# A change to a kernel

A Trainium2 kernel in Tile for eight cores. Each change is traced through the code before it is run; then its result is given, and at the end why.

## The inputs

From the reference program:

~~~python
D_MODEL = 1024
BATCH = 1
SEQ = 256
DEPTH = 1
N_ATTN_HEADS = 8
HEAD_DIM = 64
ATTN_WIDTH = N_ATTN_HEADS * HEAD_DIM
ROT_DIM = HEAD_DIM // 4
ROPE_THETA = 500000.0
MOBA_BLOCK = 256
MOBA_TOP_K = 3
Q_CHUNK = 64
SSM_WIDTH = D_MODEL // 2
SSM_GROUP = 16
N_SSM_GROUPS = SSM_WIDTH // SSM_GROUP
SSM_STATE = 64
DT_MIN = 1e-3
DT_MAX = 1e-1
D_FF = 2816
CONV_WIDTH = 3
IN_WIDTH = 3 * ATTN_WIDTH + SSM_WIDTH + 2 * D_MODEL
LN_EPS = 1e-5
DEEPNORM_ALPHA = (2.0 * DEPTH) ** 0.25
DEEPNORM_BETA = (8.0 * DEPTH) ** -0.25
NEG_INF = -1e30
kernel_name = 'moba_s5_gated_hybrid_deepnorm_block'
~~~

The reference program's inputs, by name, type and shape, before any split over the cores:

~~~text
x: bfloat16 [1, 256, 1024]
w_in: bfloat16 [1, 1024, 4096]
w_attn_proj: bfloat16 [1, 512, 1024]
ssm_a_re: bfloat16 [1, 32, 64]
ssm_a_im: bfloat16 [1, 32, 64]
ssm_log_dt: bfloat16 [1, 32]
ssm_b_re: bfloat16 [1, 32, 64, 16]
ssm_b_im: bfloat16 [1, 32, 64, 16]
ssm_c_re: bfloat16 [1, 32, 16, 64]
ssm_c_im: bfloat16 [1, 32, 16, 64]
ssm_d: bfloat16 [1, 32, 16]
w_glu: bfloat16 [1, 512, 512]
w_ssm_proj: bfloat16 [1, 512, 1024]
w_out: bfloat16 [1, 1024, 1024]
ln1_g: bfloat16 [1, 1024]
ln1_b: bfloat16 [1, 1024]
w_up: bfloat16 [1, 1024, 5632]
conv_w: bfloat16 [1, 3, 5632]
conv_b: bfloat16 [1, 5632]
w_down: bfloat16 [1, 2816, 1024]
ln2_g: bfloat16 [1, 1024]
ln2_b: bfloat16 [1, 1024]
~~~

## The kernel

This version passes the check below.

~~~python
import contextlib
import math
import ml_dtypes
import numpy as np
from concourse import bass, mybir
AX = ("core_a", "core_b", "hbm")
BF = mybir.dt.bfloat16
F32 = mybir.dt.float32
I32 = mybir.dt.int32
ACT = mybir.ActivationFunctionType
ALU = mybir.AluOpType
XAX = mybir.AxisListType.X
GROUPS = [list(range(8))]
ALPHA = 2.0 ** 0.25
EPS = 1e-5
L = 4
NCH = 256 // L
NKV = L + 1 + NCH
PIECES = [(0, 8), (8, 8), (16, 6)]
TWO_PI = 2.0 * math.pi
PI_SAFE = 3.1415925
C_COS, C_SIN = 0, 64
NCF = 128
def input_shard_spec():
    return {
        "w_attn_proj": (None, None, AX),
        "w_ssm_proj": (None, None, AX),
        "w_out": (None, None, AX),
        "w_down": (None, None, AX),
        "ssm_a_re": (None, AX, None),
        "ssm_a_im": (None, AX, None),
        "ssm_log_dt": (None, AX),
        "ssm_b_re": (None, AX, None, None),
        "ssm_b_im": (None, AX, None, None),
        "ssm_c_re": (None, AX, None, None),
        "ssm_c_im": (None, AX, None, None),
        "ssm_d": (None, AX, None),
    }
def _const_tables():
    cf = np.zeros((128, NCF), np.float32)
    inv = 500000.0 ** (-np.arange(0, 16, 2, dtype=np.float32) / np.float32(16))
    ang = np.arange(256, dtype=np.float32)[:, None] * inv[None, :].astype(np.float32)
    cs = np.concatenate([np.cos(ang), np.cos(ang)], axis=1)
    sn = np.concatenate([np.sin(ang), np.sin(ang)], axis=1)
    cf[:, C_COS:C_COS + 64] = cs.reshape(2, 128, 1, 16).repeat(2, 2).transpose(1, 0, 2, 3).reshape(128, 64)
    cf[:, C_SIN:C_SIN + 64] = sn.reshape(2, 128, 1, 16).repeat(2, 2).transpose(1, 0, 2, 3).reshape(128, 64)
    cb = np.zeros((128, 512), np.float32)
    cb[:, 0:128] = np.eye(128)
    cb[:, 128:256] = np.where(np.arange(128)[None, :] > np.arange(128)[:, None], -1e30, 0.0)
    hi = np.float32(ml_dtypes.bfloat16(ALPHA))
    cb[:, 256:384] = np.eye(128) * hi
    cb[:, 384:512] = np.eye(128) * np.float32(ml_dtypes.bfloat16(ALPHA - hi))
    return cf, cb.astype(ml_dtypes.bfloat16)
def kernel(tc, ins, outs):
    nc = tc.nc
    V, S, G, T, SP = nc.vector, nc.scalar, nc.gpsimd, nc.tensor, nc.sync
    cf_np, cb_np = _const_tables()
    cf_d = nc.inline_tensor(cf_np, name="const_f32")
    cb_d = nc.inline_tensor(cb_np, name="const_bf16")
    ENG = mybir.EngineType
    with (
        tc.manual_schedule(engines={ENG.PE, ENG.DVE, ENG.Activation, ENG.Pool, ENG.SP}),
        tc.sbuf_pool(name="sb", bufs=1) as P,
        tc.psum_pool(name="pt", bufs=2) as PT,
        tc.psum_pool(name="pm", bufs=6) as PM,
        contextlib.ExitStack() as comm,
    ):
        def sb(name, shape, dt=BF):
            return P.tile(shape, dt, name=name, tag=name)
        def ptr(name, shape):
            return PT.tile(shape, BF, name=name, tag="pt")
        def pmm(name, shape=(128, 512)):
            return PM.tile(list(shape), F32, name=name, tag="pm")
        P4 = "R (p j) f -> S (R p) j f"
        PT2 = "R p f -> S p R f"
        yg = sb("yg", [128, 2, 4, 128])
        ag = sb("ag", [128, 4, 256])
        wsg = sb("wsg", [128, 8, 8], F32)
        mg = sb("mg", [128, 2, 8, 128])
        rr = sb("rr", [128, 2, 8, 128])
        sg = sb("sg", [128, 8, 2], F32)
        acts = [sb("ac%d" % t, [128, J, 256]) for t, (j0, J) in enumerate(PIECES[:2])]
        ac2 = [sb("ac2%d" % a, [128, PIECES[2][1], 128]) for a in range(2)]
        sg2 = sb("sg2", [128, 8, 4], F32)
        rr2 = sb("rr2", [128, 2, 8, 128])
        gathered = [yg, ag, wsg, mg, rr, sg, *acts, *ac2, sg2, rr2]
        def exchange(parts, behind=(), between=None):
            sent = [send(*p) for p in parts]
            for tile_ in behind:
                G.memset(tile_, 0.0)
            for n, x in enumerate(sent):
                take(x)
                if n == 0 and between is not None:
                    between()
        ones = sb("ones", [128, 512])
        V.memset(ones[:], 1.0)
        epst = sb("epst", [128, 1], F32)
        V.memset(epst[:], EPS)
        stp = sb("stp", [128, 3, NCH], F32)
        for i, v in enumerate((1.0, 4.0, 1.0)):
            V.memset(stp[:, i, :], float(L) if i == 1 else v)
        kv = sb("kv", [128, NKV], F32)
        V.tensor_tensor_scan(kv[:, 0:L + 1], stp[:, 0, 0:L + 1], stp[:, 2, 0:L + 1], -1.0, ALU.mult, ALU.add)
        V.tensor_tensor_scan(kv[:, L + 1:], stp[:, 0, :], stp[:, 1, :], -float(L), ALU.mult, ALU.add)
        warm = sb("warm", [1, 8], F32)
        xs = sb("xs", [128, 2, 1024])
        ldt = sb("ldt", [128, 2])
        are = sb("are", [128, 2])
        aim = sb("aim", [128, 2])
        bre = sb("bre", [128, 2, 2, 16])
        cri = sb("cri", [64, 2, 64])
        dsk = sb("dsk", [64, 1])
        cb = sb("cb", [128, 512])
        cf = sb("cf", [128, NCF], F32)
        SP.dma_start(out=xs[:, 0, :], in_=ins["x"][0][0:128, :])
        SP.dma_start(out=are[:], in_=ins["ssm_a_re"][0].flatten().rearrange("(t q) -> q t", q=128))
        SP.dma_start(out=xs[:, 1, :], in_=ins["x"][0][128:256, :])
        ldv = ins["ssm_log_dt"][0].rearrange("(t g) -> g t", g=2)
        S.dma_start(out=ldt[0:64, :], in_=ldv[0].partition_broadcast(64))
        S.dma_start(out=cb[:, 0:128], in_=cb_d[:, 0:128])
        S.activation(warm[:, 0:1], ones[0:1, 0:1], ACT.Exp)
        for c, nm in enumerate(("ssm_b_re", "ssm_b_im")):
            S.dma_start(out=bre[:, c], in_=ins[nm][0].rearrange("(t g) p h -> (g p) t h", g=2))
        G.dma_start(out=aim[:], in_=ins["ssm_a_im"][0].flatten().rearrange("(t q) -> q t", q=128))
        G.dma_start(out=ldt[64:128, :], in_=ldv[1].partition_broadcast(64))
        cc = comm.enter_context(tc.collective(replica_groups=GROUPS, shared_outs=[t_[:] for t_ in gathered], sems=16))
        slots = iter(cc.sems)
        def send(out, in_, pat):
            slot = next(slots)
            sizes = {"sizes": {"p": 16}} if pat is P4 else {}
            inc = cc.remote_dma_broadcast_einops(out, in_, remote_sem=slot, repeat=pat, **sizes)
            return slot, inc, out
        def take(sent):
            slot, inc, out = sent
            cc.wait_inc(slot, inc, acquire=[out])
        for c, nm in enumerate(("ssm_c_re", "ssm_c_im")):
            G.dma_start(out=cri[:, c], in_=ins[nm][0].rearrange("g h p -> (g h) p"))
        G.dma_start(out=cf[:], in_=cf_d[:, :])
        G.dma_start(out=dsk[:], in_=ins["ssm_d"][0].rearrange("g h -> (g h)").unsqueeze(1))
        G.dma_start(out=cb[:, 128:512], in_=cb_d[:, 128:512])
        kT = sb("kT", [64, L + 1, 64])
        V.memset(kT[:, 0, :], 0.0)
        wbd = sb("wbd", [128, 2, 2, L, 64])
        cpbd = sb("cpbd", [128, 2, 2, L + 1, 64])
        for w in (wbd, cpbd):
            V.memset(w[:].rearrange("p a b c d -> p (a b c d)").bitcast(F32), 0.0)
        cri2 = sb("cri2", [64, 2, 2, 64])
        G.tensor_copy(cri2[:], cri[:].unsqueeze(2).to_broadcast([64, 2, 2, 64]))
        lnb = sb("lnb", [128, 8])
        lbp = sb("lbp", [128, 8, 32])
        G.memset(lbp[:], 0.0)
        cw = sb("cw", [128, 3, 8], F32)
        V.memset(cw[:], 0.0)
        gbs = sb("gbs", [128, 2, 384])
        G.memset(gbs[:, :, 352:384], 0.0)
        gb_bc = sb("gb_bc", [128, 2, 1024])
        ub = sb("ub", [128, 3, 2, 258])
        pid = SP.partition_id()
        w_in = ins["w_in"][0]
        wqkv = sb("wqkv", [128, 8, 3, 64])
        wu = sb("wu", [128, 8, 64])
        def load_win(dst, col, n):
            SP.dma_start(out=dst, in_=w_in[:, bass.ds(pid * n + col, n)].rearrange("(q j) n -> q j n", j=8))
        load_win(wqkv[:, :, 0, :], 0, 64)
        load_win(wqkv[:, :, 1, :], 512, 64)
        load_win(wu[:], 1536, 64)
        load_win(wqkv[:, :, 2, :], 1024, 64)
        wg = sb("wg", [128, 8, 2, 128])
        for i in range(2):
            load_win(wg[:, :, i, :], 2048 + 1024 * i, 128)
        lnc = sb("lnc", [128, 1])
        cwr = sb("cwr", [8, 352])
        rows = sb("rows", [128, 2, 128])
        SP.dma_start(out=lnc[:], in_=ins["ln1_g"][0][bass.ds(pid * 128, 128)].unsqueeze(1))
        SP.dma_start(out=lnb[:], in_=ins["ln1_b"][0].rearrange("(q j) -> q j", j=8))
        for i in range(2):
            SP.dma_start(out=cwr[3 * i:3 * i + 3, :], in_=ins["conv_w"][0][:, bass.ds(pid * 352 + 2816 * i, 352)])
            SP.dma_start(out=cwr[6 + i:7 + i, :], in_=ins["conv_b"][:, bass.ds(pid * 352 + 2816 * i, 352)])
        wa = sb("wa", [128, 4, 128])
        SP.dma_start(out=wa[:], in_=ins["w_attn_proj"][0].rearrange("(q j) n -> q j n", j=4))
        wglu = sb("wglu", [128, 4, 512])
        SP.dma_start(out=wglu[:], in_=ins["w_glu"][0].rearrange("(q j) n -> q j n", j=4))
        ws = sb("ws", [128, 4, 128])
        SP.dma_start(out=ws[:], in_=ins["w_ssm_proj"][0].rearrange("(q j) n -> q j n", j=4))
        xo = sb("xo", [128, 2, 128])
        SP.dma_start(out=xo[:], in_=ins["x"][0][:, bass.ds(pid * 128, 128)].rearrange("(a p) n -> p a n", p=128))
        wout = sb("wout", [128, 8, 128])
        SP.dma_start(out=wout[:], in_=ins["w_out"][0].rearrange("(q j) n -> q j n", j=8))
        wup = sb("wup", [128, 8, 2, 352])
        def load_up(i, h):
            rows_ = slice(2 * h, 2 * h + 2)
            G.memset(wup[0:1, 2 * h:2 * h + 1, i, 0:1], 0.0)
            SP.dma_start(
                out=wup[:, rows_, i, :],
                in_=ins["w_up"][0][:, bass.ds(pid * 352 + 2816 * i, 352)].rearrange("(q j) n -> q j n", j=8)[:, rows_, :],
            )
        wdn = [sb("wdn%d" % t, [128, J, 128]) for t, (j0, J) in enumerate(PIECES)]
        wdv = ins["w_down"][0].rearrange("(r f) n -> r f n", r=8)
        ident = cb[:, 0:128]
        mask = cb[:, 128:256]
        cosv = cf[:, C_COS:C_COS + 64].rearrange("p (a i r) -> p a i r", a=2, i=2)
        sinv = cf[:, C_SIN:C_SIN + 64].rearrange("p (a i r) -> p a i r", a=2, i=2)
        pf = pmm("pf")
        def keep_clock(n):
            for _ in range(n):
                T.matmul(pf[:], lhsT=ones[:, 0:128], rhs=ones[:], start=True, stop=True)
        keep_clock(9)
        dt_t = sb("dt_t", [128, 2], F32)
        S.activation(dt_t[:], ldt[:], ACT.Exp)
        den = sb("den", [128, 4, 2], F32)
        th = sb("th", [128, 2], F32)
        ar = sb("ar", [128, 2], F32)
        V.tensor_mul(ar[:], are[:], dt_t[:])
        V.tensor_mul(th[:], aim[:], dt_t[:])
        magk = sb("magk", [128, 2, L + 1], F32)
        V.tensor_mul(magk[:], kv[:, 0:L + 1].unsqueeze(1).to_broadcast([128, 2, L + 1]), ar[:].unsqueeze(2).to_broadcast([128, 2, L + 1]))
        angt = sb("angt", [128, 2, NKV], F32)
        V.tensor_mul(angt[:], kv.unsqueeze(1).to_broadcast([128, 2, NKV]), th[:].unsqueeze(2).to_broadcast([128, 2, NKV]))
        mag = sb("mag", [128, 2, L + 1], F32)
        S.activation(mag[:], magk[:], ACT.Exp)
        S.activation(warm[:, 1:2], mag[0:1, 0, 0:1], ACT.Sin)
        d0 = sb("d0", [128, 2, 2, NCH], F32)
        for c in range(2):
            G.tensor_copy(d0[:, c], mag[:, :, L:L + 1].to_broadcast([128, 2, NCH]))
        G.memset(d0[:, :, :, 0:1], 0.0)
        qi = sb("qi", [128, 2, NKV], I32)
        V.tensor_scalar(qi[:], angt[:], 1.0 / TWO_PI, None, ALU.mult)
        V.tensor_mul(den[:, 0], are[:], are[:])
        V.tensor_mul(den[:, 1], aim[:], aim[:])
        sarg = sb("sarg", [128, 2, 2, NKV], F32)
        rr0 = sb("rr0", [128, 2, NKV], F32)
        V.scalar_tensor_tensor(rr0[:], qi[:], -TWO_PI, angt[:], ALU.mult, ALU.add)
        V.tensor_add(den[:, 2], den[:, 0], den[:, 1])
        V.tensor_scalar(sarg[:, 0], rr0[:], PI_SAFE, -PI_SAFE, ALU.min, ALU.max)
        V.reciprocal(den[:, 3], den[:, 2])
        inv = sb("inv", [128, 2, 2], F32)
        xT = sb("xT", [128, 2, 8, 128])
        xsv = xs[:].rearrange("p a (q j) -> p a j q", j=8)
        def x_transpose(a):
            ptx = ptr("pxt", [128, 8, 128])
            for j in range(8):
                T.transpose(ptx[:, j, :], xsv[:, a, j, :], ident)
            return ptx
        ptx0 = x_transpose(0)
        rr1 = sb("rr1", [128, 2, NKV], F32)
        V.scalar_tensor_tensor(rr1[:], sarg[:, 0], -1.0, sarg[:, 0], ALU.mult, ALU.max)
        V.tensor_mul(inv[:, 0], are[:], den[:, 3])
        V.tensor_scalar(sarg[:, 1], rr1[:], -1.0, math.pi / 2, ALU.mult, ALU.add)
        V.scalar_tensor_tensor(inv[:, 1], aim[:], -1.0, den[:, 3], ALU.mult, ALU.mult)
        V.tensor_copy(xT[:, 0], ptx0[:])
        ptx1 = x_transpose(1)
        sc = sb("sc", [128, 2, 2, NKV], F32)
        S.activation(sc[:], sarg[:], ACT.Sin)
        S.copy(xT[:, 1], ptx1[:])
        pct = ptr("pct", [128, 2, 64])
        for c in range(2):
            T.transpose(pct[:, c, :], cri2[:, c], cb[0:64, 0:64])
        keep_clock(3)
        cTc = sb("cTc", [128, 2, 2, 16])
        for t in range(2):
            for g2 in range(2):
                g = 2 * t + g2
                S.copy(cTc[64 * g2:64 * g2 + 64, :, t, :], pct[64 * g2:64 * g2 + 64, :, 16 * g:16 * g + 16])
        pw = sb("pw", [128, 2, 2, L + 1], F32)
        V.tensor_mul(pw[:, 0], mag[:], sc[:, 1, :, 0:L + 1])
        V.tensor_mul(pw[:, 1], mag[:], sc[:, 0, :, 0:L + 1])
        pwd = sb("pwd", [128, 2, 2, L], F32)
        V.tensor_sub(pwd[:], pw[:, :, :, 1:L + 1], pw[:, :, :, 0:L])
        pzz = sb("pzz", [128, 2, 2, 2, L], F32)
        for c in range(2):
            V.tensor_mul(pzz[:, c], pwd[:], inv[:, c].unsqueeze(1).unsqueeze(3).to_broadcast([128, 2, 2, L]))
        pz = sb("pz_", [128, 2, 2, L], F32)
        V.tensor_sub(pz[:, 0], pzz[:, 0, 0], pzz[:, 1, 1])
        V.tensor_add(pz[:, 1], pzz[:, 0, 1], pzz[:, 1, 0])
        w4 = sb("w4", [128, 4, 2, L, 16], F32)
        wk = sb("wk", [128, 2, 2, L, 16])
        sh = [128, 2, L, 16]
        def pb(c):
            return pz[:, c].unsqueeze(3).to_broadcast(sh)
        def bbc(c):
            return bre[:, c].unsqueeze(2).to_broadcast(sh)
        pq = pmm("pq", (128, 2, 2, 64))
        def qk_proj(a):
            for j in range(8):
                T.matmul(pq[:, a], lhsT=xT[:, a, j, :], rhs=wqkv[:, j, 0:2, :], start=j == 0, stop=j == 7)
        for a in range(2):
            qk_proj(a)
        qk = sb("qk", [128, 2, 2, 64])
        rot = sb("rot", [128, 2, 2, 2, 16], F32)
        pu = pmm("pu", (64, 256))
        for j in range(8):
            T.matmul(pu[:], lhsT=wu[:, j, :], rhs=xT[:, :, j, :], start=j == 0, stop=j == 7)
        uT = sb("uT", [128, 256])
        S.copy(qk[:, :, :, 16:64], pq[:, :, :, 16:64])
        G.tensor_mul(w4[:, 2], pb(0), bbc(1))
        V.tensor_mul(w4[:, 0], pb(0), bbc(0))
        V.tensor_mul(w4[:, 1], pb(1), bbc(1))
        V.tensor_mul(w4[:, 3], pb(1), bbc(0))
        V.tensor_sub(wk[:, :, 0], w4[:, 0], w4[:, 1])
        V.scalar_tensor_tensor(wk[:, :, 1], w4[:, 2], -1.0, w4[:, 3], ALU.mult, ALU.subtract)
        for t in range(2):
            for g2 in range(2):
                g = 2 * t + g2
                o_, i_ = wbd[64 * g2:64 * g2 + 64, t, :, :, 16 * g:16 * g + 16], wk[64 * g2:64 * g2 + 64, t]
                if t == 0:
                    V.tensor_copy(o_, i_)
                else:
                    S.copy(o_, i_)
        S.copy(uT[0:64, :], pu[:])
        S.copy(uT[64:128, 1:256], pu[:, 0:255])
        V.tensor_mul(rot[:, 0], pq[:, :, :, 0:16], cosv)
        V.tensor_mul(rot[:, 1], pq[:, :, :, 0:16], sinv)
        V.tensor_sub(qk[:, :, :, 0:8], rot[:, 0, :, :, 0:8], rot[:, 1, :, :, 8:16])
        V.tensor_add(qk[:, :, :, 8:16], rot[:, 1, :, :, 0:8], rot[:, 0, :, :, 8:16])
        pwt = [ptr("pwt", [128, 2, 2, 128]), PM.tile([128, 2, 2, 128], BF, name="pwt1", tag="pm")]
        wT = sb("wT", [128, 2, 2, 2, 128])
        for t in range(2):
            for c in range(2):
                for m in range(L // 2):
                    T.transpose(pwt[t][:, c, m, :], wbd[:, t, c, 2 * m:2 * m + 2, :], ident)
        V.tensor_copy(wT[:, 0], pwt[0][:])
        V.tensor_copy(wT[:, 1], pwt[1][:])
        pqt = ptr("pqt", [64, 2, 256])
        for i in range(2):
            for a in range(2):
                T.transpose(pqt[:, i, a * 128:(a + 1) * 128], qk[:, a, i, :], ident)
        qkT = sb("qkT", [64, 2, 256])
        S.copy(qkT[:], pqt[:])
        S.activation(warm[:, 2:3], sc[0:1, 0, 0, 0:1], ACT.Exp)
        dgd = sb("dgd", [64, 64])
        G.tensor_mul(dgd[:], cb[0:64, 0:64], dsk[:, 0:1].to_broadcast([64, 64]))
        cp4 = sb("cp4", [128, 4, 2, L + 1, 16], F32)
        cpc = sb("cpc", [128, 2, 2, L + 1, 16])
        shc = [128, 2, L + 1, 16]
        for n, (c, d) in enumerate(((0, 0), (1, 1), (0, 1), (1, 0))):
            G.tensor_mul(cp4[:, n], cTc[:, c].unsqueeze(2).to_broadcast(shc), pw[:, d].unsqueeze(3).to_broadcast(shc))
        G.tensor_sub(cpc[:, 0], cp4[:, 0], cp4[:, 1])
        G.tensor_add(cpc[:, 1], cp4[:, 2], cp4[:, 3])
        for t in range(2):
            for g2 in range(2):
                g = 2 * t + g2
                G.tensor_copy(cpbd[64 * g2:64 * g2 + 64, :, t, :, 16 * g:16 * g + 16], cpc[64 * g2:64 * g2 + 64, :, t])
        dgc = sb("dgc", [128, 3, 6, 128])
        def conv_diag(E, t, k):
            M = 16 * PIECES[t][1]
            E.tensor_scalar(dgc[0:M, t, k, 0:M], cb[0:M, 0:M], cw[0:M, t, k:k + 1], None, ALU.mult)
        pe = pmm("pe", (128, 2, 2, NCH))
        uTv = uT[:].rearrange("p (j s) -> p s j", s=L)
        for c in range(2):
            for t in range(2):
                for m in range(L // 2):
                    T.matmul(pe[:, c, t, :], lhsT=wT[:, t, c, m, :], rhs=uTv[:, L - 1 - 2 * m, :], start=m == 0, stop=m == L // 2 - 1)
        pS = [pmm("pS", (128, 256)) for a in range(2)]
        T.matmul(pS[0][:, 0:128], lhsT=ident, rhs=mask, start=True, stop=False)
        T.matmul(pS[0][:, 0:128], lhsT=qkT[:, 0, 0:128], rhs=qkT[:, 1, 0:128], start=False, stop=True)
        T.matmul(pS[1][:], lhsT=qkT[:, 0, 128:256], rhs=qkT[:, 1, :], start=True, stop=False)
        T.matmul(pS[1][:, 128:256], lhsT=ident, rhs=mask, start=False, stop=True)
        cos4 = sc[:, 1, :, L + 1:].unsqueeze(1).to_broadcast([128, 2, 2, NCH])
        sin4 = sc[:, 0, :, L + 1:].unsqueeze(1).to_broadcast([128, 2, 2, NCH])
        mm1 = sb("mm1", [128, 2, 2, NCH], F32)
        mm2 = sb("mm2", [128, 2, 2, NCH], F32)
        V.tensor_mul(mm1[:], pe[:], cos4)
        V.tensor_mul(mm2[:], pe[:], sin4)
        mx = sb("mx", [128, 2], F32)
        nmx = sb("nmx", [128, 2], F32)
        V.reduce_max(mx[:, 0:1], pS[0][:, 0:128], XAX)
        V.reduce_max(mx[:, 1:2], pS[1][:], XAX)
        ff = sb("ff", [128, 2, 2, NCH], F32)
        V.tensor_sub(ff[:, 0], mm1[:, 0], mm2[:, 1])
        V.tensor_scalar(nmx[:], mx[:], -0.125, None, ALU.mult)
        V.tensor_add(ff[:, 1], mm1[:, 1], mm2[:, 0])
        gg = sb("gg", [128, 2, 2, NCH], F32)
        V.tensor_tensor_scan(
            gg[:].rearrange("p a b c -> p (a b c)"), d0[:].rearrange("p a b c -> p (a b c)"),
            ff[:].rearrange("p a b c -> p (a b c)"), 0.0, ALU.mult, ALU.add,
        )
        pv = pmm("pv", (128, 2, 64))
        for a in range(2):
            for j in range(8):
                T.matmul(pv[:, a], lhsT=xT[:, a, j, :], rhs=wqkv[:, j, 2, :], start=j == 0, stop=j == 7)
        pcw = ptr("pcw", [128, 3, 8])
        for t, (j0, J) in enumerate(PIECES):
            M = 16 * J
            T.transpose(pcw[0:M, t, :], cwr[:, 16 * j0:16 * (j0 + J)], cb[0:8, 0:8])
        vt = sb("vt", [128, 2, 64])
        S.copy(vt[:], pv[:])
        S.copy(cw[:, 0:2, :], pcw[:, 0:2, :])
        S.copy(cw[0:96, 2, :], pcw[0:96, 2, :])
        for t, k in ((0, 3), (0, 4), (0, 5), (1, 3), (1, 4)):
            conv_diag(G, t, k)
        pg = [pmm("pg", (128, 256)) for i in range(2)]
        def gate_proj(i, j0=0, j1=8):
            for j in range(j0, j1):
                T.matmul(pg[i][:], lhsT=wg[:, j, i, :], rhs=xT[:, :, j, :], start=j == 0, stop=j == 7)
        pk = pmm("pk", (64, L, 64))
        for k in range(L):
            if k == 0:
                T.matmul(pk[:, 0, :], lhsT=dgd[:], rhs=cb[0:64, 0:64], start=True, stop=False)
            n = 0
            for t in range(2):
                for c in range(2):
                    T.matmul(pk[:, k, :], lhsT=wbd[:, t, c, k, :], rhs=cpbd[:, c, t, 0, :], start=n == 0 and k > 0, stop=n == 3)
                    n += 1
        gate_proj(0, 0, 8)
        pr = sb("pr", [128, 2, 256])
        sm = sb("sm", [128, 2], F32)
        S.activation(pr[:, 0, 0:128], pS[0][:, 0:128], ACT.Exp, bias=nmx[:, 0:1], scale=0.125, accum_out=sm[:, 0:1])
        S.activation(pr[:, 1, :], pS[1][:], ACT.Exp, bias=nmx[:, 1:2], scale=0.125, accum_out=sm[:, 1:2])
        S.copy(kT[:, 1:L + 1, :], pk[:])
        S.activation(warm[:, 3:4], sm[0:1, 1:2], ACT.Gelu_apprx_tanh)
        gate_proj(1, 0, 4)
        py = pmm("py", (128, L // 2, NCH))
        uTp = uTv[0:64].rearrange("p (m s) j -> p s m j", s=2)
        for s in range(2):
            T.matmul(py[:], lhsT=kT[:, 1 - s:3 - s, :], rhs=uTp[:, s], start=s == 0, stop=False)
        for s in range(2):
            T.matmul(py[:, 1, :], lhsT=kT[:, 3 - s:5 - s, :], rhs=uTp[:, s, 0, :], start=False, stop=False)
        mm3 = sb("mm3", [128, 2, 2, NCH], F32)
        mm4 = sb("mm4", [128, 2, 2, NCH], F32)
        V.tensor_mul(mm3[:], gg[:], cos4)
        V.tensor_mul(mm4[:], gg[:], sin4)
        hh = sb("hh", [128, 2, 2, NCH])
        V.tensor_add(hh[:, 0], mm3[:, 0], mm4[:, 1])
        V.tensor_sub(hh[:, 1], mm3[:, 1], mm4[:, 0])
        rs = sb("rs", [128, 2], F32)
        V.reciprocal(rs[:], sm[:])
        pn = sb("pn", [128, 2, 256])
        V.tensor_scalar(pn[:, 0, 0:128], pr[:, 0, 0:128], rs[:, 0:1], None, ALU.mult)
        V.tensor_scalar(pn[:, 1, :], pr[:, 1, :], rs[:, 1:2], None, ALU.mult)
        for m in range(L // 2):
            n = 0
            for c in range(2):
                for t in range(2):
                    n += 1
                    T.matmul(py[:, m, 1:NCH], lhsT=cpbd[:, c, t, 2 * m + 1:2 * m + 3, :], rhs=hh[:, c, t, 0:NCH - 1], start=False, stop=n == 4 and m == L // 2 - 1)
        yT = sb("yT", [64, 2, 128])
        yTv = yT[:].rearrange("p a (j m g) -> p a g m j", g=2, m=L // 2)
        for a in range(2):
            for g in range(2):
                S.activation(yTv[:, a, g], py[64 * g:64 * g + 64, :, 32 * a:32 * a + 32], ACT.Gelu_apprx_tanh)
        ppt = ptr("ppt", [128, 3, 128])
        T.transpose(ppt[:, 0, :], pn[:, 0, 0:128], ident)
        T.transpose(ppt[:, 1, :], pn[:, 1, 0:128], ident)
        T.transpose(ppt[:, 2, :], pn[:, 1, 128:256], ident)
        pnT = sb("pnT", [128, 3, 128])
        S.copy(pnT[:], ppt[:])
        pxm = PT.tile([128, 2], F32, name="pxm", tag="pt")
        for a in range(2):
            for j in range(8):
                T.matmul(pxm[:, a:a + 1], lhsT=xT[:, a, j, :], rhs=ones[:, 0:1], start=j == 0, stop=j == 7)
        lncf = sb("lncf", [128, 1], F32)
        V.tensor_copy(lncf[:], lnc[:])
        identf = sb("identf", [128, 128], F32)
        V.tensor_copy(identf[:], ident)
        cws = sb("cws", [128, 2, 3, 2], F32)
        V.reduce_sum(cws[:, 0], cw[:, :, 0:6].rearrange("p t (i k) -> p t i k", i=2), XAX)
        for t, k in ((1, 5), (2, 3), (2, 4), (2, 5)):
            conv_diag(V, t, k)
        xnm = sb("xnm", [128, 2], F32)
        xoc = sb("xoc", [128, 2, 128])
        V.tensor_scalar(xnm[:], pxm[:], -1.0 / 1024, None, ALU.mult)
        V.tensor_copy(lbp[:, :, 0:1], lnb[:].unsqueeze(2))
        for a in range(2):
            V.tensor_scalar(xoc[:, a], xo[:, a], xnm[:, a:a + 1], None, ALU.add)
        wsl = sb("wsl", [128, 8], F32)
        V.reduce_sum(wsl[:], wout[:], XAX)
        gate_proj(1, 4, 6)
        keep_clock(1)
        pa = pmm("pa", (64, 256))
        T.matmul(pa[:, 0:128], lhsT=vt[:, 0, :], rhs=pnT[:, 0, :], start=True, stop=True)
        T.matmul(pa[:, 128:256], lhsT=vt[:, 0, :], rhs=pnT[:, 1, :], start=True, stop=False)
        T.matmul(pa[:, 128:256], lhsT=vt[:, 1, :], rhs=pnT[:, 2, :], start=False, stop=True)
        aT = sb("aT", [64, 256])
        S.copy(aT[:], pa[:])
        sent = [send(yg[:, a], yT[:, a, :], P4) for a in range(2)]
        load_up(0, 0)
        load_up(0, 1)
        sent += [send(ag[:], aT[:], P4), send(wsg[:], wsl[:], PT2)]
        for i, h in ((0, 2), (0, 3), (1, 0), (1, 1)):
            load_up(i, h)
        for x in sent:
            take(x)
        gate_proj(1, 6, 8)
        tg = sb("tg", [128, 2, 256], F32)
        ga = sb("ga", [128, 2, 256], F32)
        S.activation(tg[:, 0], pg[0][:], ACT.Tanh, scale=0.5)
        tz = sb("tz", [128, 2, 4, 128])
        s2 = sb("s2", [128, 2, 4, 128])
        wgluv = wglu[:].rearrange("q j (m i) -> q j i m", i=4)
        pSs = pmm("pSs", (128, 2, 128))
        pA = pmm("pA", (128, 2, 128))
        m1 = sb("m1", [128, 2, 128], F32)
        m2 = sb("m2", [128, 2, 128], F32)
        mb = sb("mb", [128, 2, 128])
        def glu_mm(a, h):
            p = pmm("pz", (128, 2, 128))
            for i in range(2):
                for j in range(4):
                    T.matmul(p[:, i, :], lhsT=wgluv[:, j, 2 * h + i, :], rhs=yg[:, a, j, :], start=j == 0, stop=j == 3)
            return p
        def glu_act(a, h, p):
            ii = slice(2 * h, 2 * h + 2)
            S.activation(tz[:, a, ii], p[:], ACT.Tanh, scale=0.5)
        def glu_mul(a, h):
            ii = slice(2 * h, 2 * h + 2)
            if a == 0:
                V.scalar_tensor_tensor(s2[:, a, ii], tz[:, a, ii], 1.0, yg[:, a, ii, :], ALU.add, ALU.mult)
            else:
                V.tensor_mul(s2[:, a, ii], tz[:, a, ii], yg[:, a, ii, :])
        def s_proj(a, js, src=None, start=False, stop=False):
            for j in js:
                m = s2[:, a, j, :] if src is None else src[:, a, j, :]
                T.matmul(pSs[:, a, :], lhsT=ws[:, j, :], rhs=m, start=start and j == js[0], stop=stop and j == js[-1])
        def a_proj(a):
            for j in range(4):
                T.matmul(pA[:, a, :], lhsT=wa[:, j, :], rhs=ag[:, j, a * 128:(a + 1) * 128], start=j == 0, stop=j == 3)
        def merge_mul(a):
            V.tensor_mul(m2[:, a], pSs[:, a, :], ga[:, 1, a * 128:(a + 1) * 128])
        def merge_add(a):
            V.tensor_add(mb[:, a, :], m2[:, a], m1[:, a])
        def attn_gate(a):
            V.tensor_mul(m1[:, a], pA[:, a, :], ga[:, 0, a * 128:(a + 1) * 128])
        for t, k in ((0, 0), (0, 1), (0, 2), (2, 0), (2, 1)):
            conv_diag(G, t, k)
        V.tensor_scalar(ga[:, 0], tg[:, 0], 0.5, 0.5, ALU.mult, ALU.add)
        z00 = glu_mm(0, 0)
        glu_act(0, 0, z00)
        S.activation(tg[:, 1], pg[1][:], ACT.Tanh, scale=0.5)
        glu_mul(0, 0)
        V.tensor_scalar(ga[:, 1], tg[:, 1], 0.25, 0.25, ALU.mult, ALU.add)
        z01 = glu_mm(0, 1)
        glu_act(0, 1, z01)
        glu_mul(0, 1)
        z10 = glu_mm(1, 0)
        glu_act(1, 0, z10)
        s_proj(0, (0, 1), start=True)
        z11 = glu_mm(1, 1)
        glu_act(1, 1, z11)
        a_proj(0)
        nws = sb("nws", [128, 8], F32)
        nwm = sb("nwm", [128, 8], F32)
        V.reduce_sum(nws[:], wsg[:].rearrange("p r j -> p j r"), XAX)
        glu_mul(1, 0)
        V.tensor_scalar(nwm[:], nws[:], -1.0 / 1024, None, ALU.mult)
        attn_gate(0)
        s_proj(0, (2, 3), stop=True)
        merge_mul(0)
        glu_mul(1, 1)
        merge_add(0)
        wouc = sb("wouc", [128, 8, 128])
        def centre_v(js):
            for j in js:
                V.tensor_scalar(wouc[:, j], wout[:, j], nwm[:, j:j + 1], None, ALU.add)
        for j in range(4):
            S.activation(wouc[:, j], wout[:, j], ACT.Identity, bias=nwm[:, j:j + 1])
        a_proj(1)
        attn_gate(1)
        s_proj(1, (0, 1, 2, 3), src=yg, start=True)
        s_proj(1, (0, 1, 2, 3), stop=True)
        centre_v((4,))
        merge_mul(1)
        merge_add(1)
        centre_v((5, 6, 7))
        conv_diag(V, 2, 2)
        sent = []
        for a in range(2):
            sent.append(send(mg[:, a], mb[:, a, :], P4))
        load_up(1, 2)
        load_up(1, 3)
        for x in sent:
            take(x)
        px = [pmm("px", (128, 128)) for a in range(2)]
        for a in range(2):
            for i in range(2):
                T.matmul(px[a][:], lhsT=xoc[:, a, :], rhs=cb[:, 256 + 128 * i:384 + 128 * i], start=i == 0, stop=False)
        pgbs = [pmm("pgb", (128, 352)), None]
        def bias_up(i, js=range(8)):
            if pgbs[i] is None:
                pgbs[i] = pmm("pgb", (128, 352))
            pgb = pgbs[i]
            for j in js:
                r = 32 * (j % 4)
                T.matmul(pgb[r:r + 32, :], lhsT=lbp[:, j, :], rhs=wup[:, j, i, :], start=j < 4, stop=j >= 4, tile_position=(0, r))
            if js[-1] == 7:
                (V.tensor_copy if i else S.copy)(gbs[:, i, 0:352], pgb[:])
        bias_up(0)
        S.activation(warm[:, 4:5], epst[0:1, 0:1], ACT.Sqrt)
        rg = sb("rg", [128, 2, 128])
        sq = sb("sq", [128, 2, 128])
        rf = sb("rf", [128, 2, 128], F32)
        for a in range(2):
            for j in range(8):
                T.matmul(px[a][:], lhsT=wouc[:, j, :], rhs=mg[:, a, j, :], start=False, stop=j == 7)
            V.tensor_scalar(rg[:, a, :], px[a][:], lncf[:, 0:1], None, ALU.mult)
            S.activation(sq[:, a, :], px[a][:], ACT.Square, scale=1.0 / 32)
        for a in range(2):
            S.activation(rf[:, a, :], px[a][:], ACT.Copy, scale=lncf[:, 0:1])
        bias_up(1, range(0, 6))
        keep_clock(1)
        p1 = pmm("p1", (128, 2))
        for a in range(2):
            T.matmul(p1[:, a:a + 1], lhsT=sq[:, a, :], rhs=ones[:, 0:1], start=True, stop=True)
        st = sb("st", [128, 2], F32)
        V.tensor_copy(st[:], p1[:])
        sent = [send(rr[:, 0], rg[:, 0, :], P4)]
        sent += [send(rr[:, 1], rg[:, 1, :], P4), send(sg[:], st[:], PT2)]
        for w in [rows[0:1, 0:1, 0:1], gb_bc[0:1, :, 0:1]] + [w[0:1, 0:1, 0:1] for w in wdn]:
            G.memset(w, 0.0)
        for x in sent:
            take(x)
        for i, nm in enumerate(("ln1_b", "ln2_g")):
            SP.dma_start(out=rows[:, i, :], in_=ins[nm][0][bass.ds(pid * 128, 128)].partition_broadcast(128))
        for t, (j0, J) in enumerate(PIECES):
            SP.dma_start(out=wdn[t][:], in_=wdv[:, 16 * j0:16 * (j0 + J), :].rearrange("r (p j) n -> r p (j n)", j=J))
        for i, nm in enumerate(("ln2_g", "ln2_b")):
            SP.dma_start(out=gb_bc[:, i, :], in_=ins[nm][0].partition_broadcast(128))
        def token_stats(tag, sg_t):
            red = sb("red" + tag, [128, 2, 2], F32)
            cst = sb("cst" + tag, [128, 6, 2], F32)
            V.reduce_sum(red[:], sg_t[:].rearrange("p r (s a) -> p s a r", s=2), XAX)
            V.scalar_tensor_tensor(cst[:, 1], red[:, 0], -1.0 / 1048576, red[:, 0], ALU.mult, ALU.mult)
            V.tensor_scalar(cst[:, 5], red[:, 0], -1.0 / 1024, None, ALU.mult)
            V.scalar_tensor_tensor(cst[:, 2], cst[:, 1], EPS, red[:, 1], ALU.add, ALU.add)
            V.tensor_scalar(cst[:, 2], cst[:, 2], EPS, None, ALU.max)
            S.activation(cst[:, 4], cst[:, 2], ACT.Sqrt)
            return red, cst
        order = [(t, i) for t in range(3) for i in (0, 1)]
        pups = {}
        def up_main(n, a, js=range(8)):
            t, i = order[n]
            j0, J = PIECES[t]
            M = 16 * J
            if n not in pups:
                pups[n] = pmm("pup", (128, 2, 128))
            p = pups[n]
            for j in js:
                o, r = (p[0:M], rr[:, :, j, :]) if a is None else (p[0:M, a, :], rr[:, a, j, :])
                T.matmul(o, lhsT=wup[:, j, i, 16 * j0:16 * (j0 + J)], rhs=r, start=j == 0, stop=j == 7)
        def up_evac(n, a=None):
            t, i = order[n]
            M = 16 * PIECES[t][1]
            if a is None:
                V.tensor_mul(ub[0:M, t, i, 2:258], pups[n][0:M], rstd[0:M, :])
            else:
                ta = slice(128 * a, 128 * a + 128)
                V.tensor_mul(ub[0:M, t, i, 2 + 128 * a:130 + 128 * a], pups[n][0:M, a, :], rstd[0:M, ta])
        gls = {}
        def conv_gate(t, h=slice(0, 256)):
            M = 16 * PIECES[t][1]
            if t not in gls:
                gls[t] = sb("gl%d" % t, [128, 256])
            n = h.stop - h.start
            pc = pmm("pc", (128, n))
            for k in range(3):
                T.matmul(pc[0:M], lhsT=dgc[0:M, t, 3 + k, 0:M], rhs=ub[0:M, t, 1, k + h.start:k + h.stop], start=k == 0, stop=k == 2)
            S.activation(gls[t][0:M, h], pc[0:M], ACT.Gelu_apprx_tanh, bias=cwb[0:M, t, 1:2])
        ats = {}
        cvs = {}
        def conv_tap(t):
            M = 16 * PIECES[t][1]
            cv = cvs[t] = sb("cv%d" % t, [128, 2, 256])
            S.activation(cv[0:M, 0], ub[0:M, t, 0, 2:258], ACT.Identity, bias=cwb[0:M, t, 0:1], scale=cw[0:M, t, 2:3])
        def conv_val(t, part=None):
            M = 16 * PIECES[t][1]
            cv = cvs[t]
            if part != 1:
                ats[t] = sb("at%d" % t, [128, 256])
                V.scalar_tensor_tensor(cv[0:M, 1], ub[0:M, t, 0, 1:257], cw[0:M, t, 1:2], cv[0:M, 0], ALU.mult, ALU.add)
            if part != 0:
                V.scalar_tensor_tensor(cv[0:M, 0], ub[0:M, t, 0, 0:256], cw[0:M, t, 0:1], cv[0:M, 1], ALU.mult, ALU.add)
        pvs = {}
        def conv_val_pe(t, halves=(slice(0, 256),)):
            M = 16 * PIECES[t][1]
            if t not in pvs:
                ats[t] = sb("at%d" % t, [128, 256])
                pvs[t] = pmm("pcv", (128, 256))
            for h in halves:
                for k in range(3):
                    T.matmul(pvs[t][0:M, h], lhsT=dgc[0:M, t, k, 0:M], rhs=ub[0:M, t, 0, k + h.start:k + h.stop], start=k == 0, stop=k == 2)
        def conv_out(t, ta=slice(0, 256)):
            M = 16 * PIECES[t][1]
            if t in pvs:
                V.scalar_tensor_tensor(ats[t][0:M, ta], pvs[t][0:M, ta], cwb[0:M, t, 0:1], gls[t][0:M, ta], ALU.add, ALU.mult)
                return
            V.tensor_mul(ats[t][0:M, ta], cvs[t][0:M, 0, ta], gls[t][0:M, ta])
        red1 = sb("red1", [128, 2], F32)
        rstc = sb("rstc", [128, 2, 2], F32)
        V.reduce_sum(red1[:], sg[:].rearrange("p r a -> p a r"), XAX)
        S.activation(rstc[:, 0], red1[:], ACT.Sqrt, bias=epst[:, 0:1])
        V.reciprocal(rstc[:, 1], rstc[:, 0])
        S.activation(warm[:, 5:6], rstc[0:1, 0, 0:1], ACT.Gelu_apprx_tanh)
        up_main(0, 0)
        up_main(1, 0)
        bias_up(1, range(6, 8))
        up_main(0, 1)
        up_main(1, 1, range(0, 5))
        pbc = pmm("pbc", (128, 256))
        for a in range(2):
            T.transpose(pbc[:, a * 128:(a + 1) * 128], rstc[:, 1, a:a + 1].to_broadcast([128, 128]), identf[:])
        rstd = sb("rstd", [128, 256], F32)
        V.tensor_copy(rstd[:], pbc[:])
        up_main(1, 1, range(5, 8))
        pbw = PT.tile([128, 3, 2], F32, name="pbw", tag="pt")
        for t in range(3):
            for i in range(2):
                T.matmul(pbw[:, t, i:i + 1], lhsT=gbs[:, i, 128 * t:128 * t + 128], rhs=ones[:, 0:1], start=True, stop=True)
        cwb = sb("cwb", [128, 3, 2], F32)
        V.tensor_scalar(ub[:, :, :, 0:2], pbw[:].unsqueeze(3).to_broadcast([128, 3, 2, 2]), -1.0, None, ALU.mult)
        V.tensor_mul(cws[:, 1], cws[:, 0], pbw[:])
        up_evac(0)
        V.tensor_add(cwb[:], cws[:, 1], cw[:, :, 6:8])
        up_evac(1)
        conv_tap(0)
        up_main(2, None)
        up_evac(2)
        conv_val(0)
        up_main(3, None, range(0, 4))
        conv_gate(0)
        conv_tap(1)
        conv_out(0)
        up_main(3, None, range(4, 8))
        up_evac(3)
        up_main(4, None)
        conv_gate(1)
        conv_val(1, 0)
        up_evac(4)
        conv_val(1, 1)
        conv_out(1)
        for a in range(2):
            up_main(5, a)
            if a == 0:
                conv_val_pe(2)
        for a in range(2):
            up_evac(5, a)
        def act(t, j, a):
            return ac2[a][:, j, :] if t == 2 else acts[t][:, j, a * 128:(a + 1) * 128]
        pd = [pmm("pd", (128, 128)) for a in range(2)]
        def down(t, a, js=None):
            j0, J = PIECES[t]
            for j in js or range(J):
                T.matmul(pd[a][:], lhsT=act(t, j, a), rhs=wdn[t][:, j, :], start=j0 + j == 0, stop=j0 + j == 21)
        sent = [send(acts[t][:], ats[t][:], P4) for t in range(2)]
        take(sent[0])
        down(0, 0, range(0, 6))
        conv_gate(2, slice(0, 128))
        conv_gate(2, slice(128, 256))
        down(0, 0, range(6, 8))
        down(0, 1)
        for a in range(2):
            conv_out(2, slice(128 * a, 128 * a + 128))
        prt = PT.tile([128, 2, 128], F32, name="prt", tag="pt")
        for a in range(2):
            T.transpose(prt[:, a, :], rf[:, a, :], identf[:])
        sent += [send(ac2[a][:], ats[2][0:96, 128 * a:128 * a + 128], P4) for a in range(2)]
        for x in sent[1:]:
            take(x)
        ht = sb("ht", [128, 2, 128], F32)
        for a in range(2):
            V.scalar_tensor_tensor(ht[:, a, :], prt[:, a, :], rstc[:, 1, a:a + 1], rows[:, 0, :], ALU.mult, ALU.add)
        S.activation(warm[:, 6:7], epst[0:1, 0:1], ACT.Sqrt)
        for t in (1, 2):
            for a in range(2):
                down(t, a)
        r2 = sb("r2", [128, 2, 128], F32)
        sq2 = sb("sq2", [128, 2, 128])
        st2 = sb("st2", [128, 4], F32)
        r2g = sb("r2g", [128, 2, 128])
        for a in range(2):
            V.scalar_tensor_tensor(r2[:, a, :], ht[:, a, :], ALPHA, pd[a][:], ALU.mult, ALU.add, accum_out=st2[:, a:a + 1])
        S.activation(sq2[:, 0, :], r2[:, 0, :], ACT.Square, scale=1.0 / 32, accum_out=st2[:, 2:3])
        V.scalar_tensor_tensor(sq2[:, 1, :], r2[:, 1, :], 1.0 / 1024, r2[:, 1, :], ALU.mult, ALU.mult, accum_out=st2[:, 3:4])
        for a in range(2):
            V.tensor_mul(r2g[:, a, :], r2[:, a, :], rows[:, 1, :])
        po = [[pmm("po") for n in range(2)] for a in range(2)]
        dgs = sb("dgs", [128, 3, 2, 128])
        def po_add(a, n, lhsT, rhs, start, stop):
            T.matmul(po[a][n][:], lhsT=lhsT, rhs=rhs, start=start, stop=stop)
        def diag(E, i, a, col):
            E.tensor_scalar(dgs[:, i, a, :], ident, col, None, ALU.mult)
        late = {}
        def stats2():
            red2, cst2 = late["cst"] = token_stats("b", sg2)
            V.reciprocal(cst2[:, 3], cst2[:, 4])
            V.tensor_mul(cst2[:, 0], cst2[:, 5], cst2[:, 3])
            diag(G, 2, 0, cst2[:, 0, 0:1])
        for a in range(2):
            po_add(a, 1, ident, gb_bc[:, 1, 512:1024], True, False)
        keep_clock(4)
        exchange([(sg2[:], st2[:], PT2)] + [(rr2[:, a], r2g[:, a, :], PT2) for a in range(2)], between=stats2)
        red2, cst2 = late["cst"]
        diag(V, 0, 0, cst2[:, 5, 0:1])
        diag(V, 1, 0, cst2[:, 4, 0:1])
        diag(V, 0, 1, cst2[:, 5, 1:2])
        diag(V, 1, 1, cst2[:, 4, 1:2])
        diag(V, 2, 1, cst2[:, 0, 1:2])
        ob = sb("ob", [128, 2, 1024])
        for a in range(2):
            po_add(a, 0, ident, rr2[:, a, 0:4, :], True, False)
            po_add(a, 0, dgs[:, 0, a, :], gb_bc[:, 0, 0:512], False, False)
            po_add(a, 0, dgs[:, 1, a, :], gb_bc[:, 1, 0:512], False, True)
            S.activation(ob[:, a, 0:512], po[a][0][:], ACT.Copy, scale=cst2[:, 3, a:a + 1])
            po_add(a, 1, dgs[:, 2, a, :], gb_bc[:, 0, 512:1024], False, True)
            V.scalar_tensor_tensor(
                ob[:, a, 512:1024].rearrange("p (r f) -> p r f", r=4), rr2[:, a, 4:8, :], cst2[:, 3, a:a + 1],
                po[a][1][:].rearrange("p (r f) -> p r f", r=4), ALU.mult, ALU.add,
            )
            for n in range(2):
                cols = slice(n * 512, (n + 1) * 512)
                (S if a == 1 and n == 0 else SP).dma_start(out=outs[0][0][a * 128:(a + 1) * 128, cols], in_=ob[:, a, cols])
~~~

## The check

Each version is built for the chip and then run in the instruction-level simulator with its race detector on. The run must end, and the outputs must be finite and agree with the reference within bounds. A version can fail by a data race, a semaphore race, a deadlock, NaN or inf, wrong values, a read of memory that it has not written, or a refusal by the build. The simulator fills memory that was never written with NaN and refuses most reads of bytes that still belong to an earlier tile. Tile gives a tile its slot at its first write; tiles of one tag take their slots in the order in which the code first writes them, while other ready work may be reordered; a deadlock over slots is found when the kernel is built.

## Change 1, to the kernel above

~~~diff
--- before.py
+++ after.py
@@ -444,6 +444,7 @@
         T.transpose(ppt[:, 2, :], pn[:, 1, 128:256], ident)
         pnT = sb("pnT", [128, 3, 128])
         S.copy(pnT[:], ppt[:])
+        gate_proj(1, 4, 8)
         pxm = PT.tile([128, 2], F32, name="pxm", tag="pt")
         for a in range(2):
             for j in range(8):
@@ -464,8 +465,6 @@
             V.tensor_scalar(xoc[:, a], xo[:, a], xnm[:, a:a + 1], None, ALU.add)
         wsl = sb("wsl", [128, 8], F32)
         V.reduce_sum(wsl[:], wout[:], XAX)
-        gate_proj(1, 4, 6)
-        keep_clock(1)
         pa = pmm("pa", (64, 256))
         T.matmul(pa[:, 0:128], lhsT=vt[:, 0, :], rhs=pnT[:, 0, :], start=True, stop=True)
         T.matmul(pa[:, 128:256], lhsT=vt[:, 0, :], rhs=pnT[:, 1, :], start=True, stop=False)
@@ -473,14 +472,12 @@
         aT = sb("aT", [64, 256])
         S.copy(aT[:], pa[:])
         sent = [send(yg[:, a], yT[:, a, :], P4) for a in range(2)]
-        load_up(0, 0)
         load_up(0, 1)
         sent += [send(ag[:], aT[:], P4), send(wsg[:], wsl[:], PT2)]
-        for i, h in ((0, 2), (0, 3), (1, 0), (1, 1)):
+        for i, h in ((0, 2), (0, 3), (1, 0), (1, 1), (1, 2)):
             load_up(i, h)
         for x in sent:
             take(x)
-        gate_proj(1, 6, 8)
         tg = sb("tg", [128, 2, 256], F32)
         ga = sb("ga", [128, 2, 256], F32)
         S.activation(tg[:, 0], pg[0][:], ACT.Tanh, scale=0.5)
@@ -525,11 +522,11 @@
         V.tensor_scalar(ga[:, 0], tg[:, 0], 0.5, 0.5, ALU.mult, ALU.add)
         z00 = glu_mm(0, 0)
         glu_act(0, 0, z00)
+        glu_mul(0, 0)
         S.activation(tg[:, 1], pg[1][:], ACT.Tanh, scale=0.5)
-        glu_mul(0, 0)
-        V.tensor_scalar(ga[:, 1], tg[:, 1], 0.25, 0.25, ALU.mult, ALU.add)
         z01 = glu_mm(0, 1)
         glu_act(0, 1, z01)
+        V.tensor_scalar(ga[:, 1], tg[:, 1], 0.25, 0.25, ALU.mult, ALU.add)
         glu_mul(0, 1)
         z10 = glu_mm(1, 0)
         glu_act(1, 0, z10)
@@ -537,16 +534,16 @@
         z11 = glu_mm(1, 1)
         glu_act(1, 1, z11)
         a_proj(0)
+        s_proj(0, (2, 3), stop=True)
+        attn_gate(0)
+        merge_mul(0)
+        merge_add(0)
+        glu_mul(1, 0)
         nws = sb("nws", [128, 8], F32)
         nwm = sb("nwm", [128, 8], F32)
         V.reduce_sum(nws[:], wsg[:].rearrange("p r j -> p j r"), XAX)
-        glu_mul(1, 0)
         V.tensor_scalar(nwm[:], nws[:], -1.0 / 1024, None, ALU.mult)
-        attn_gate(0)
-        s_proj(0, (2, 3), stop=True)
-        merge_mul(0)
         glu_mul(1, 1)
-        merge_add(0)
         wouc = sb("wouc", [128, 8, 128])
         def centre_v(js):
             for j in js:
@@ -565,7 +562,6 @@
         sent = []
         for a in range(2):
             sent.append(send(mg[:, a], mb[:, a, :], P4))
-        load_up(1, 2)
         load_up(1, 3)
         for x in sent:
             take(x)
~~~

### Trace

1. The diff, hunk by hunk.
 - Hunk 1 adds `gate_proj(1, 4, 8)` after `S.copy(pnT[:], ppt[:])`; it touches `pg[1]` (tag "pm"), `wg` and `xT`.
 - Hunk 2 drops `gate_proj(1, 4, 6)` and `keep_clock(1)` (`pf`).
 - Hunk 3 drops `load_up(0, 0)`, adds `(1, 2)` to the load loop, and drops `gate_proj(1, 6, 8)`; it touches `wup`.
 - Hunk 4 moves `glu_mul(0, 0)` ahead of the tanh into `tg[:, 1]`, and moves the write of `ga[:, 1]` after `glu_act(0, 1, z01)`.
 - Hunk 5 reorders `s_proj(0, (2, 3))`, `attn_gate(0)`, the merges, `glu_mul(1, 0)` and the `nws` reduction.
 - Hunk 6 drops the later `load_up(1, 2)`.

2. Is the `pg[1]` accumulation still whole? The kept `gate_proj(1, 0, 4)` runs j = 0..3 with start at j = 0. The new call runs j = 4..7 with stop at j = 7. That is eight products, each once, all on TensorE, before the tanh reads `pg[1]`. Other matmuls fall between the halves, but they write other tiles, and the Trainium skill's PSUM page limits a start flag's clearing to the bank that the output is in. The sum stays complete.

3. Does dropping one `keep_clock(1)` remove data? It writes only `pf`, which no instruction reads. `pf` stays in use through later calls, up to `keep_clock(4)`, so its slot is held as before.

4. Does hunk 4 read `ga[:, 1]` or `tg[:, 1]` early? `tg[:, 1]` is written by S, then `z01` and its tanh, then V writes `ga[:, 1]`. Its first reader is `merge_mul(0)`, after `a_proj(0)`. `glu_mul(0, 0)` reads `tz[:, 0, 0:2]`, written by `glu_act(0, 0, z00)`. Every write precedes its read.

5. Can the "pm" slots deadlock? Around the gating the live tiles are `pf`, `pg[0]`, `pg[1]`, then z00, z01, z10, `pSs`, z11, `pA`, against six slots. `pg[0]` is released by the first tanh; `pg[1]` by the second, which precedes z01's tanh and waits on no later tile. Each z tile is released by its own `glu_act`, which precedes the next tile's. No release depends on a tile written later in the order, so no cycle appears.

6. Hunk 5 operands. `s_proj(0, (2, 3), stop=True)` reads `s2[:, 0, 2:4]`, written by `glu_mul(0, 1)`, which is earlier. `attn_gate(0)` reads `pA[:, 0]` after `a_proj(0)`. `merge_mul(0)` reads `pSs[:, 0]` after its stop, and `merge_add(0)` needs `m1` and `m2`, both written. `nwm` is still written before the Identity activations that take it as bias. `glu_mul(1, 0)` and `glu_mul(1, 1)` precede the second half of `s_proj(1, ...)`. All hold.

7. Which parts of `wup` are loaded now? `load_up(i, h)` writes `wup[:, 2h:2h+2, i, :]`. The full set is i in 0..1 and h in 0..3, eight calls. Those left after the change:
 - `load_up(0, 1)`: j = 2, 3, i = 0.
 - The loop `((0, 2), (0, 3), (1, 0), (1, 1), (1, 2))`: j = 4..7 for i = 0, and j = 0..5 for i = 1.
 - `load_up(1, 3)`: j = 6, 7, i = 1.
 That makes seven calls. (1, 2) merely moved, but (0, 0) vanished. Does another line write `wup[:, 0:2, 0, :]`? The only writers are the memset and the `SP.dma_start` inside `load_up`, and the hunk offsets leave no room for a hidden addition. Nobody writes those 2 × 352 bf16 per partition.

8. Who reads them? `bias_up(0)` runs `rhs=wup[:, j, i, :]` with i = 0 and j = 0..7; its first matmul, j = 0, reads all 352 columns of the unwritten row, and j = 1 follows. `up_main(0, ...)` reads `wup[:, j, 0, ...]` as weights too. `wup` has its own tag with one slot, so the bytes belong to it but hold only the NaN fill. That NaN would pass through the matmul into `pgb`, `gbs[:, 0]`, and `cwb`.

9. Weighing. The reorderings in steps 2 to 6 close. The missing `load_up(0, 0)` is certain on every schedule and is met first at `bias_up(0)`, j = 0. The forecast is a read of never-written memory, with NaN as its consequence should the read itself be let through.

Verdict before the run: it reads memory that it has not written, or goes out of bounds (chance of passing: 2 in 100).

### Result

The version read memory that it had not written, or went out of bounds.

~~~text
concourse.bass_interp.WorkerFailure: Worker process crashed during simulation: 2 (exit code 1), 3 (exit code 1), 4 (exit code 1), 6 (exit code 1), 7 (exit code 1)
Worker 2 raised RuntimeError: Attempt to read data for sbuf tensor wup_203 (id: 53) accessed memory that's uninitialized
(The other workers' errors are in this exception's `raised`, and on stderr.)
~~~

## Trying a fix

Step 7 found it, and step 8 its first reader: the message's `wup_203` (id 53) is `wup`, whose piece `load_up(0, 0)` the change dropped. Workers 2, 3, 4, 6 and 7 crashed; worker 2's error is printed. The missing call has to return before `bias_up(0)`.

~~~diff
--- before.py
+++ after.py
@@ -473,4 +473,5 @@
         S.copy(aT[:], pa[:])
         sent = [send(yg[:, a], yT[:, a, :], P4) for a in range(2)]
+        load_up(0, 0)
         load_up(0, 1)
         sent += [send(ag[:], aT[:], P4), send(wsg[:], wsl[:], PT2)]
~~~

All eight calls of `load_up` are present again, each writing its own two rows of `wup` once, before `bias_up(0)` reads them. The restored call stands where the passing kernel has it and takes no new space. The failing version already built, so a slot deadlock is unlikely. What remains is a fault in the reordered gating that the crash hid; steps 2 to 6 show none. Chance of passing: 95 in 100.

The patched version passed the check.

The run confirms that the missing load was the fault; the patched version was not run on a chip. The patch cures it by supplying the real weights, and gives up one part of the change: the Pool memset and the DMA issue of `load_up(0, 0)` stand again between the `yg` sends and the `ag` send. By the code, putting `(0, 0)` into the later loop before `take` would also supply them (not run). The reorderings passed together; none was tested alone. Of the eight pieces, `bias_up(0)` reads only the four with i = 0; the others are first read by `bias_up(1)` or `up_main(1, 0)`. In each piece the memset writes one element that the DMA then writes again.

## Why change 1 failed

The check's rule decides it: an ordinary matmul's read of bytes that were never written is refused. Before the change, `load_up(0, 0)`, between the `yg` sends and the `ag` send, was the sole writer of `wup[:, 0:2, 0, :]`, and Tile made the matmuls that read it wait for its DMA.

A chip would be harmed too: by the code, no other line brings those rows in, so the bias and up projections would multiply whatever bytes SBUF held (not run).

The trace in hindsight. Step 7 decided it by enumerating the eight (i, h) pairs and finding (0, 0) without a writer; step 8 then reached the first reader in TensorE's code order. Step 5 lists the tiles in the code's order of first writes, but its line "No release depends on a tile written later in the order" is false: `pSs` is first written at `s_proj(0, (0, 1), start=True)` and last read by `merge_mul(1)`, which needs `glu_mul(1, 1)` and so z11, a tile first written after `pSs`. Its "waits on no later tile" also fails for `pg[1]` where ScalarE keeps the code's order, since that tanh stands behind `glu_act(0, 0, z00)`. Its conclusion that no slot cycle arises is settled by the build reaching simulation and by the patched version passing. The message settles step 9's doubt: the read itself was refused.

To carry over. When a change moves or drops calls that each load one slice of a tile, list every index of the full set and match each to a remaining call that stands before the first read of that slice.
